# A change to a kernel

A Trainium2 kernel in raw Bass. Each change is traced through the code before it is run; then its result is given, and at the end why.

## The inputs

From the reference program:

~~~python
D_MODEL = 1024
BATCH = 1
SEQ = 256
DEPTH = 1
CHUNK = 64
D_MIX = D_MODEL
N_GROUPS = 4
GROUP_W = D_MIX // N_GROUPS
HEAD_DIM = 64
FOX_HEADS = GROUP_W // HEAD_DIM
FOX_DH = HEAD_DIM
Q_BLOCK = 128
FOX_BIAS_INIT = 2.0
GDN_HEADS = GROUP_W // HEAD_DIM
GDN_DK = HEAD_DIM
GDN_DV = HEAD_DIM
GDN_CONV = 4
HG_HEADS = GROUP_W // HEAD_DIM
HG_DK = HEAD_DIM
HG_DV = HEAD_DIM
HG_KW = HG_HEADS * HG_DK
GLA_HEADS = GROUP_W // HEAD_DIM
GLA_DV = HEAD_DIM
GLA_DK = HEAD_DIM // 2
GLA_KW = GLA_HEADS * GLA_DK
GLA_RANK = 16
GLA_NORM = 16.0
LA_BLOCK = 16
D_FF = ((8 * D_MODEL // 3 + 255) // 256) * 256
FFN_CONV = 3
EPS = 1e-6
IN_SIZES = (
    3 * GROUP_W, FOX_HEADS,
    3 * GROUP_W, GDN_HEADS, GDN_HEADS, GROUP_W,
    HG_KW, HG_KW, GROUP_W, GROUP_W,
    2 * GLA_KW, GROUP_W, GLA_RANK, GROUP_W,
)
IN_COLS = sum(IN_SIZES)
DEPTH_2 = 2
N_A_LAYERS = DEPTH_2 // 2
N_B_LAYERS = DEPTH_2 - N_A_LAYERS
CONV_WIDTH = 3
N_HEADS = 8
HEAD_DIM_2 = D_MODEL // (2 * N_HEADS)
def setup_inputs(seed=0):
    out = dict(first_inputs(seed))
    for name, value in second_inputs(seed + 1).items():
        if name != "x":
            out[name + "_2"] = value
    return out
def setup_inputs(seed=0):
    import zlib
    import numpy as np
    out = dict(_drawn_inputs(seed))
    spreads = {}
    factors = {'fox_b_f': 67.952, 'gla_b_gk': 3.324, 'ffn_conv_b': 2.87, 'g_pre_ple_2': 4.64}
    for name, (base, spread) in spreads.items():
        noise = np.random.default_rng([zlib.crc32(name.encode()), seed]).standard_normal(out[name].shape)
        drawn = base * np.exp(spread * noise) if base else spread * noise
        out[name] = jnp.asarray(drawn.astype(out[name].dtype))
    for name, factor in factors.items():
        out[name] = (out[name] * factor).astype(out[name].dtype)
    return out
~~~

## The kernel

This version passes the check below. Parts that the changes do not touch are left out, as marked.

~~~python
import math
from contextlib import ExitStack
import numpy as np
import concourse.bass as bass
from concourse import mybir
F = mybir.dt.float32
R = mybir.dt.float32r
I32 = mybir.dt.int32
ALU = mybir.AluOpType
ACT = mybir.ActivationFunctionType
AX = mybir.AxisListType.X
P = 128
# ... lines 13 to 15 left out
KC = D // P
BLK = 2048
RING = 3
# ... lines 19 to 25 left out
DH = 64
CHUNK = 64
GROUP = 256
TABLES = "natural_log_exp_and_others"
STEP = {}
# ... lines 31 to 33 left out
    STEP[_name] = N_BLOCKS
# ... lines 35 to 56 left out
for _name, _n in (("fox_b_f", 4), ("gdn_dt", 4), ("gdn_a_log", 4), ("fox_qn", 64), ("fox_kn", 64), ("fox_on", 64),
                  ("gdn_on", 64), ("hg_on", 64), ("gla_on", 64), ("b_gk", 128), ("lambda", 256)):
# ... lines 59 to 66 stand in the diff
    "gates_by_act": ("small_ready", "masks_rounded", "gates_exp", "gate_exps"),
    "gates_by_dve": ("gates_z", "gates_ready"),
# ... lines 69 to 77 left out
N_HEADS = 8
# ... lines 79 to 81 left out
def build(nc, weights, small_in, x_in, masks_in, ident_in, channel_in, row_in, w_gk_in, p_in, table_in,
          onehot_in, flip_in, out):
    bias_dram = nc.dram_tensor("bias_by_distance", (N_HEADS, N_DIST), F, kind="Internal").ap()
    with ExitStack() as ctx:
        sems = {}
        def sem(name):
            if name not in sems:
                sems[name] = ctx.enter_context(nc.semaphore(name))
            return sems[name]
        def sb(name, shape, dt=F):
            return ctx.enter_context(nc.sbuf_tensor(name, shape, dt))
        raw = sb("raw", [P, RING, BLK])
        w_hi = sb("w_hi", [P, RING, BLK], R)
        w_lo = sb("w_lo", [P, RING, BLK], R)
# ... lines 96 to 103 left out
        eps = sb("eps", [P, 1])
# ... lines 105 to 185 left out
        PS = ctx.enter_context(nc.psum_tensor("PS", [P, 8, 512], F))
        sq4 = xn.rearrange("p t n -> p (t n)").rearrange("p (b n) -> p b n", b=4)
# ... lines 188 to 196 left out
        z_gate = place([P, 2, TOK])
        z_up = place([P, 2, TOK])
# ... lines 199 to 208 left out
        sum_x = place([P, 512])
# ... lines 210 to 213 left out
        bias_t = place([P, N_HEADS, TOK])
        bias_rev = q_t
        flip = place([P, P])
        lg1 = [place([P, 2, TOK]) for _ in range(2)]
        lg0 = [place([P, 2, P]) for _ in range(2)]
# ... lines 219 to 222 left out
        lam = place([P, 8])
        att_stat = [place([P, 16]) for _ in range(2)]
        assert arena["at"] <= ARENA - 2 * KC * TOK
        sum_1 = sq[:, 0:512]
# ... lines 227 to 249 left out
        def pair_bank(t, h):
            bank, at = (h % 2, (t * 2 + h // 2) * P) if h < 4 else (h - 2, t * P)
            return PS[:, bank, at:at + P]
        def chunk_pair_bank(t, h, c):
            bank, at = (h % 2, (t * 2 + h // 2) * CHUNK) if h < 4 else (h - 2, t * CHUNK)
# ... lines 255 to 263 left out
        raw_loaded = [sem(f"raw_loaded{s}") for s in range(RING)]
        hi_ready, lo_ready, block_used = sem("hi_ready"), sem("lo_ready"), sem("block_used")
        bank_summed, x_chunk = sem("bank_summed"), sem("x_chunk")
        hi_chunk, lo_chunk = sem("hi_chunk"), sem("lo_chunk")
        def once(event):
            for group, events in ONCE.items():
                if event in events:
                    return sem(group), events.index(event) + 1
        def chunk_at(p, c):
            return KC * (p + (p > 5)) + c + 1
        block = ctx.enter_context(nc.Block())
        @block.sync
# ... lines 276 to 285 stand in the diff
            sp.dma_start(row[:, :], row_in.partition_broadcast(P)).then_inc(sem("mix_inputs"), 16)
            sp.dma_start(w_gk, w_gk_in).then_inc(sem("mix_inputs"), 16)
            sp.dma_start(masks, masks_in).then_inc(sem("mix_inputs"), 16)
            whole = (N_BLOCKS - RING) // RING
            with sp.Fori(1, 1 + whole) as i:
                for s in range(RING):
                    sp.wait_ge(lo_ready, RING * i + (s - RING + 1))
                    sp.dma_start(raw[:, s, :], weights[bass.ds(RING * i + (s - 1), 1)].rearrange("a p n -> (a p) n")) \
                        .then_inc(raw_loaded[s], 16)
            for n in range(RING + whole * RING, N_BLOCKS):
                sp.wait_ge(lo_ready, n - RING + 1)
                sp.dma_start(raw[:, n % RING, :], weights[n - 1]).then_inc(raw_loaded[n % RING], 16)
            for b in range(4):
                sp.wait_ge(x_chunk, 7 * KC + 2 * b + 2)
                sp.dma_start(out[:, 2 * b * TOK:(2 * b + 2) * TOK], x[:, 2 * b:2 * b + 2, :].rearrange("p k n -> p (k n)")) \
                    .then_inc(sem("stored"), 16)
            sp.wait_ge(sem("stored"), 16 * 4)
        @block.gpsimd
        def _(pool):
            own, count = sem("pool_own"), [0]
            def link(ins):
# ... lines 307 to 348 stand in the diff
                return pe.matmul(o, lhs, rhs, start=start, stop=stop)
# ... lines 350 to 356 stand in the diff
                    if f == 1:
# ... lines 358 to 363 stand in the diff
                            o = PS[:, bank, f * TOK:(f + 1) * TOK]
# ... lines 365 to 378 left out
            def columns_by_chunk(p, n0, banks, operand):
                a_hi, a_lo = operand
                for k in range(KC):
                    for lo in range(2):
                        pe.wait_ge(lo_chunk if lo else hi_chunk, chunk_at(p, k))
                        for j, bank in enumerate(banks):
                            slot = (n0 + j) % RING
# ... lines 386 to 397 left out
            def channel_rows(n0, slot, operand, k0, first, final, bank_of=lambda c: c // 2, signal=True, at_chunk=None):
# ... lines 399 to 410 left out
                    if final and signal and c in (1, 3, 5):
                        last.then_inc(bank_summed, 1)
# ... lines 413 to 419 stand in the diff
                if by_token:
                    for t in range(TT):
                        for half in range(2):
                            at = half * TOK + t * P
# ... lines 424 to 460 left out
            def first_columns():
                block_ready(0)
                for k in range(KC):
                    for lo in range(2):
                        pe.wait_ge(lo_chunk if lo else hi_chunk, k + 1)
# ... lines 466 to 468 left out
                        last = add(o, w_hi[:, 0, at], a[:, k, :], k == 0 and lo == 0, k == KC - 1 and lo == 1)
                        if k == KC - 1 and lo == 1:
                            last.then_inc(block_used, 1)
# ... lines 472 to 477 stand in the diff
                            o = PS[:, 5, f * TOK:(f + 1) * TOK]
                            last = add(o, w_hi[:, 1, at], a[:, k, :], k == 0 and f == 0 and lo == 0, k == KC - 1 and lo == 1)
                            if lo == 0:
                                add(o, w_lo[:, 1, at], a[:, k, :])
                last.then_inc(block_used, 1)
# ... lines 483 to 764 left out
                def triple(n, at, pairs_done, odd, first=False):
                    bank = 6 if odd else 4
                    pe.wait_ge(sem("gate_read"), pairs_done)
                    columns(n, slot(at), bank, (h_hi, h_lo))
                    pe.wait_ge(sem("up_read"), pairs_done)
                    columns(n + 1, slot(at + 1), bank + 1, (h_hi, h_lo))
                    pe.wait_ge(sem("hidden_split"), pairs_done)
                    channel_rows(n + 2, slot(at + 2), hid[odd], 0, first, False)
# ... lines 773 to 829 left out
            last.then_inc(sem("bias_flipped"), 1)
            def logits(h):
                pe.wait_ge(sem("kq_read"), (3, 4, 6, 8)[h // 2])
# ... lines 833 to 838 left out
                last.then_inc(sem("logits"), 1)
            def turn_weights(h):
                if h == 0:
                    pe.wait_ge(sem("bias_copied"), 1)
                if h == 6:
                    pe.wait_ge(sem("logits_read"), 8)
                if 2 <= h < 6:
                    pe.wait_ge(sem("att_copied"), h - 1)
                pe.wait_ge(sem("att_weights"), h + 1)
                bank = h % 2 if h < 6 else h
                for j in range(3):
# ... lines 850 to 856 stand in the diff
                if j == 1:
                    pe.wait_ge(sem("heads_normed"), 1)
# ... lines 859 to 862 left out
                    last = add(o[:, P:TOK], v_tok[:, 1, h * P:(h + 1) * P], at_wt[:, h % 4, 2, :], False, True)
# ... lines 864 to 901 stand in the diff
                if j == 2:
                    heads_mean(3)
# ... lines 904 to 908 left out
        def _(act):
            own, count = sem("act_own"), [0]
            def mark(ins):
                count[0] += 1
                ins.then_inc(own, 1)
            def link(ins):
                mark(ins)
                act.wait_ge(own, count[0])
            def split(n, slot, lap, steady=True):
                act.wait_ge(raw_loaded[slot], 16 * lap)
                if steady:
                    act.wait_ge(block_used, n - (RING - 1))
                act.activation(w_hi[:, slot, :], raw[:, slot, :], ACT.Copy).then_inc(hi_ready, 1)
            def ahead(n):
                if n + 2 < N_BLOCKS:
                    split(n + 2, (n + 2) % RING, (n + 2) // RING + 1, n + 2 >= RING)
            def prepare(p):
                hi = act_hi if PREP[p] == "kv" else h_hi
                for b in range(4):
                    if p == 0:
                        act.wait_ge(sem(f"x_loaded{b}"), 16)
                    for c in (2 * b, 2 * b + 1):
                        if p:
# ... lines 932 to 939 stand in the diff
                at = 0
                for part in parts:
                    n = part.shape[1]
                    mark(act.activation(part, PS[:, bank, at:at + n], ACT.Ln, scale=1.0 / D, bias=eps[:, :]))
# ... lines 944 to 958 left out
            def rstd_y(q):
                act.wait_ge(sem("y_ms"), q + 1)
                link(act.activation(r_y, PS[:, 7, 0:TOK], ACT.Ln, scale=1.0 / D, bias=eps[:, :]))
                act.activation(r_y, r_y, ACT.Exp, scale=-0.5).then_inc(sem("y_rstd"), 1)
            def mixed_hi(banks):
                for b in banks:
                    act.wait_ge(sem("mixed_turned"), b + 1)
                    act.activation(flat(act_hi[:, 2 * b:2 * b + 2, :]), PS[:, 4 + b, :], ACT.Copy).then_inc(sem("mixed_hi"), 1)
            flat = lambda v: v.rearrange("p u n -> p (u n)")
            act.preload_act_table_set(TABLES)
            act.wait_ge(sem("gains_loaded"), 16)
# ... lines 970 to 975 stand in the diff
            def gates():
                act.wait_ge(sem("mix_inputs"), 48)
                act.wait_ge(sem("small_turned"), 1)
                act.activation(small.rearrange("p t n -> p (t n)"), PS[:, 1, 0:TT * SMALL], ACT.Copy) \
# ... lines 980 to 1119 left out
            for n, what in enumerate(MIX_ORDER):
# ... lines 1121 to 1137 left out
                elif what not in CHANNEL_MAJOR:
                    act.wait_ge(block_used, n + 1)
                    for t in range(TT):
                        ins = act.activation(tokm[:, t, TOKM[what], :], bank[:, t * GROUP:(t + 1) * GROUP], ACT.Copy,
                                             scale=r_1_col[:, 2 * t:2 * t + 1])
# ... lines 1143 to 1158 left out
            def ffn(f, p):
# ... lines 1160 to 1170 left out
                def gate(q):
                    act.wait_ge(sem("gate_read"), q + (PAIRS * f + 1))
                    last_tap(y_gate, z_gate, q, 0, sem("gate_last_tap"))
                def up(q):
                    act.wait_ge(sem("gate_convolved"), q + (PAIRS * f + 1))
                    act.activation(s_gate, y_gate, ACT.Silu).then_inc(sem("gate_silu"), 1)
                    act.wait_ge(sem("up_read"), q + (PAIRS * f + 1))
                    last_tap(y_up, z_up, q, 1, sem("up_last_tap"))
                def hid_part(q, odd):
                    act.wait_ge(sem("hidden_ready"), q + (PAIRS * f + 1))
                    act.activation(hid[odd][0], hidden, ACT.Copy).then_inc(sem("hidden_hi"), 1)
                def triple(q, n_base, step, i, odd):
                    split_of(n_base + 2, step, i)
                    gate(q)
                    split_of(n_base + 3, step, i)
                    up(q)
                    split_of(n_base + 4, step, i)
                    act.wait_ge(block_used, n_base + 3 + step * i)
                    hid_part(q, odd)
# ... lines 1190 to 1207 stand in the diff
                act.preload_act_table_set(TABLES)
                ahead(n0 + 31)
# ... lines 1210 to 1213 left out
            for i in range(4):
# ... lines 1215 to 1225 left out
                act.activation(act_hi[:, 2 * i:2 * i + 2, :], hidden, ACT.Copy).then_inc(sem("sc_hi"), 1)
# ... lines 1227 to 1229 left out
            act.activation(bias_row, PS[0:N_HEADS, 5, 0:N_DIST], ACT.Copy).then_inc(sem("bias_rows"), 1)
            squares_of_y(2, 0, STEP["sc_out"] + 4)
            rstd_y(0)
            prepare(3)
            def ffn_and_ple(layer, p, q):
# ... lines 1235 to 1245 stand in the diff
                ahead(n + 2)
# ... lines 1247 to 1263 stand in the diff
                at, n = (512 * part, 512) if part < 3 else (1536 + 256 * (part - 3), 256)
                act.activation(sq4.rearrange("p b n -> p (b n)")[:, at:at + n], flat(prod)[:, at:at + n], ACT.Square) \
# ... lines 1266 to 1271 stand in the diff
                act.wait_ge(sem("logits_read"), h + 1)
                a, l1, l0 = att_stat[h % 2], lg1[h % 2], lg0[h % 2]
# ... lines 1274 to 1277 left out
                ins.then_inc(sem("att_exp"), 1)
            def copy_weights(h):
                act.wait_ge(sem("att_turned"), h + 1)
                if h >= 4:
                    act.wait_ge(sem("heads_out"), h // 2 - 1)
                bank = h % 2 if h < 6 else h
                act.activation(flat(at_wt[:, h % 4, :, :]), PS[:, bank, 0:384], ACT.Copy).then_inc(sem("att_copied"), 1)
            def values(j):
                idx = ATT_ORDER.index(("v", j))
                act.wait_ge(block_used, a0 + idx + 1)
                for t in range(TT):
                    ins = act.activation(v_tok[:, t, 256 * j:256 * j + 256], PS[:, ATT_BANK[idx], t * 256:(t + 1) * 256], ACT.Copy,
                                         scale=r_x[:, TOK + 2 * t:TOK + 2 * t + 1])
                ins.then_inc(sem("v_read"), 1)
            def head_squares(j):
                act.wait_ge(sem("heads_out"), j + 1)
                act.activation(sq4[:, j, :], PS[:, (2, 2, 5, 4)[j], :], ACT.Square).then_inc(sem("head_squares"), 1)
# ... lines 1295 to 1360 stand in the diff
            rstd_y(3)
            prepare(6)
            ffn_and_ple(1, 6, 4)
        @block.vector
        def _(dve):
            own, count = sem("dve_own"), [0]
            def mark(ins):
                count[0] += 1
                ins.then_inc(own, 1)
            def settle():
                dve.wait_ge(own, count[0])
            def link(ins):
                mark(ins)
                settle()
# ... lines 1375 to 1377 left out
            tt, ts, stt = dve.tensor_tensor, dve.tensor_scalar, dve.scalar_tensor_tensor
            def split(n, slot):
                dve.wait_ge(hi_ready, n + 1)
                tt(w_lo[:, slot, :], raw[:, slot, :], w_hi[:, slot, :].bitcast(F), ALU.subtract).then_inc(lo_ready, 1)
            def ahead(n):
                if n + 2 < N_BLOCKS:
                    split(n + 2, (n + 2) % RING)
            pair = lambda b: PS[:, b, :].rearrange("p (c n) -> p c n", c=2)
            def chunk_lo(p, c):
                hi, lo = (act_hi, act_lo) if PREP[p] == "kv" else (h_hi, h_lo)
# ... lines 1388 to 1393 stand in the diff
                    tt(act_lo[:, 2 * b:2 * b + 2, :], pair(4 + b), act_hi[:, 2 * b:2 * b + 2, :].bitcast(F), ALU.subtract) \
                        .then_inc(sem("mixed_split"), 1)
# ... lines 1396 to 1406 stand in the diff
            tt(small_t, PS[0:SMALL, 7, 0:TOK], r_1[0:SMALL, :], ALU.mult).then_inc(sem("proj_bank_read0"), 1)
            def sigmoid_rest(v):
                link(ts(v, v, 1.0, None, ALU.add))
# ... lines 1410 to 1447 left out
            def gdn_taps(s, n):
# ... lines 1449 to 1453 left out
                for d in range(1, 4):
                    for f in range(2):
                        dst = chm[:, 2 * s + f, d:TOK]
# ... lines 1457 to 1726 left out
            def add_residual(u, n_used):
# ... lines 1728 to 1740 left out
                chunk_lo(u + 1, 3)
                update(6)
# ... lines 1743 to 1749 stand in the diff
                    if half is None:
                        tt(y_scaled[b], y(b), units(r_y, 2), ALU.mult).then_inc(scaled, 1)
                    else:
                        tt(y_scaled[b][:, half, :], y(b)[:, half, :], r_y, ALU.mult).then_inc(scaled, 1)
# ... lines 1754 to 1757 left out
                lo = (lambda c: chunk_lo(u + 1, c)) if u < 7 else (lambda c: None)
# ... lines 1759 to 1765 left out
                lo(0)
                lo(1) if banks_first else update(2)
                scale(3) if banks_first else lo(1)
# ... lines 1769 to 1774 stand in the diff
                if banks_first:
                    lo(3)
# ... lines 1777 to 1782 left out
                lo(4)
                update(6)
                lo(5)
# ... lines 1786 to 1791 stand in the diff
                link(tt(sum_y, sq4[:, 0, :], sq4[:, 1, :], ALU.add))
                dve.wait_ge(sem("y_squares"), 5 * q + 3)
                tt(sum_y, sum_y, sq4[:, 2, :], ALU.add).then_inc(done, 1)
# ... lines 1795 to 1804 left out
            def ffn(f, p):
# ... lines 1806 to 1809 left out
                def read(z, bank, done, q, n_used):
                    dve.wait_ge(block_used, n_used)
                    tt(z, pair(bank), units(r_x[:, 0:TOK], 2), ALU.mult).then_inc(done, 1)
                    dve.wait_ge(done, q + (PAIRS * f + 1))
                def gate(q):
                    dve.wait_ge(sem("gate_last_tap"), q + (PAIRS * f + 1))
                    older_taps(y_gate, z_gate, lambda tap: 2 * q + (conv + tap * 2 * FT),
                               (sem("first_taps"), 4 * q + (4 * PAIRS * f + 2))).then_inc(sem("gate_convolved"), 1)
                def up(q):
                    dve.wait_ge(sem("up_last_tap"), q + (PAIRS * f + 1))
                    older_taps(y_up, z_up, lambda tap: 2 * q + (conv + tap * 2 * FT + FT),
                               (sem("first_taps"), 4 * q + (4 * PAIRS * f + 4))).then_inc(sem("up_convolved"), 1)
                    dve.wait_ge(sem("up_convolved"), q + (PAIRS * f + 1))
                    dve.wait_ge(sem("gate_silu"), q + (PAIRS * f + 1))
                    tt(hidden, s_gate, y_up, ALU.mult).then_inc(sem("hidden_ready"), 1)
                def hid_part(q, odd):
                    dve.wait_ge(sem("hidden_hi"), q + (PAIRS * f + 1))
                    tt(hid[odd][1], hidden, hid[odd][0].bitcast(F), ALU.subtract).then_inc(sem("hidden_split"), 1)
                def triple(q, n_base, step, i, odd):
                    bank = 6 if odd else 4
                    split_of(n_base + 2, step, i)
                    read(z_gate, bank, sem("gate_read"), q, n_base + 1 + step * i)
                    gate(q)
                    split_of(n_base + 3, step, i)
                    read(z_up, bank + 1, sem("up_read"), q, n_base + 2 + step * i)
                    up(q)
                    split_of(n_base + 4, step, i)
                    hid_part(q, odd)
                ahead(n0)
# ... lines 1839 to 1859 stand in the diff
                ahead(n0 + 31)
            ffn(0, 1)
            add_residual(1, STEP["ffn0"] + 3 * PAIRS)
# ... lines 1863 to 1892 left out
            add_post(2, 0, pair)
            def ffn_and_ple(layer, p, q):
                ffn(1 + layer, p)
# ... lines 1896 to 1903 stand in the diff
                row = p + 1
                def read(b, half=None):
                    c = 2 * b + 1 if half is None else 2 * b + half
# ... lines 1907 to 1911 left out
                    ins.then_inc(sem("ple_z"), 1)
# ... lines 1913 to 1927 left out
                read(3, 1)
                product(3, 0)
                product(3, 1)
# ... lines 1931 to 1936 stand in the diff
                    .then_inc(lo_chunk, 1)
            def lambda_sums():
# ... lines 1939 to 1941 left out
                dve.tensor_reduce(lam[:, 0:2], lj, AX, ALU.add).then_inc(sem("lambda_sums"), 1)
            def lambda_minus():
                dve.wait_ge(sem("lambda_exps"), 1)
                link(tt(lam[:, 2:3], lam[:, 1:2], lam[:, 0:1], ALU.subtract))
                link(ts(lam[:, 3:4], lam[:, 2:3], -LAMBDA_INIT, None, ALU.add))
            a0 = STEP["att"]
            def keys(j):
                idx = ATT_ORDER.index(("k", j))
                dve.wait_ge(block_used, a0 + idx + 1)
                tt(k_t[:, 2 * j:2 * j + 2, :], pair(ATT_BANK[idx]), units(r_x[:, 0:TOK], 2), ALU.mult).then_inc(sem("kq_read"), 1)
            def queries(j):
                idx = ATT_ORDER.index(("q", j))
                dve.wait_ge(block_used, a0 + idx + 1)
                stt(q_t[:, 2 * j:2 * j + 2, :], pair(ATT_BANK[idx]), DH ** -0.5, units(r_x[:, 0:TOK], 2), ALU.mult, ALU.mult) \
                    .then_inc(sem("kq_read"), 1)
# ... lines 1957 to 1962 stand in the diff
                    dve.tensor_tensor_reduce(l1[:, m, :], PS[:, 6 + m, 0:TOK], bias_t[:, h, :], -1.0, 3.0e38, ALU.add, ALU.min,
                                             a[:, m:m + 1])
# ... lines 1965 to 1980 stand in the diff
                    .then_inc(sem("att_weights"), 1)
            def head_norm(j):
                dve.wait_ge(sem("head_rstd"), j + 1)
                stt(q_t[:, 2 * j:2 * j + 2, :], pair((2, 2, 5, 4)[j]), 1.0 - LAMBDA_INIT,
                    sq4[:, j, :].rearrange("p (c n) -> p c n", c=2), ALU.mult, ALU.mult).then_inc(sem("heads_normed"), 1)
            def head_lo(j):
# ... lines 1987 to 1993 stand in the diff
            keys(0)
# ... lines 1995 to 2049 stand in the diff
            add_post(5, 3, pair)
            ffn_and_ple(1, 6, 4)
# ... lines 2052 to 2078 left out
        for part in (1, 2, 0):
            blocks.append(column_block(w, part * D + 256 * i))
    rows_of(a["w_sc_out_2"][0])
    for layer in range(2):
# ... lines 2083 to 2124 left out
    add = {"fox_add": c <= r, "gdn_add": same & (c <= r)}
# ... lines 2126 to 2155 left out
~~~

## The check

Each version is built for the chip and then run in the instruction-level simulator with its race detector on. The run must end, and the outputs must be finite and agree with the reference within bounds. A version can fail by a data race, a semaphore race, a deadlock, NaN or inf, wrong values, a read of memory that it has not written, or a refusal by the build. The simulator fills memory that was never written with NaN and refuses most reads of bytes that still belong to an earlier tile. The race detector takes semaphore waits and drains, with what follows from them, as order. Queue order serves between TensorE's matmuls and transposes, except in the row-tile case below; on another engine it does not order a compute instruction's write after an earlier compute instruction's read, whatever the distance. It also counts as data races, when nothing orders them, two engines on one PSUM bank and 32-partition quadrant, reads included; two matmuls from different row tiles of one tiling mode into one bank and quadrant; and two Pool instructions in which different Q7 cores both read or both write the same 16 partitions, the cores being counted from each operand's start partition. A wait on an engine's compute instruction covers its earlier compute instructions. Most reads of SBUF or PSUM bytes last written under another tensor's name are refused, padding included.

## Change 1, to the kernel above

~~~diff
--- before.py
+++ after.py
@@ -59,8 +59,8 @@
     ROW[_name] = N_ROW
     N_ROW += _n
 PREP = ("norm1", "norm2", "pre_mix0", "pre_ffn0", "pre_ple0", "kv", "pre_ffn1", "pre_ple1")
-ATT_ORDER = (("k", 0), ("k", 1), ("q", 0), ("q", 1), ("v", 0), ("k", 2), ("q", 2), ("v", 1),
-             ("k", 3), ("q", 3), ("v", 2), ("v", 3))
+ATT_ORDER = (("k", 0), ("k", 1), ("q", 0), ("q", 1), ("k", 2), ("q", 2), ("v", 0), ("k", 3), ("q", 3),
+             ("v", 1), ("v", 2), ("v", 3))
 ATT_BANK = (4, 5, 7, 4, 5, 4, 5, 4, 5, 4, 5, 4)
 T_PARTS = 5
 ONCE = {
@@ -276,10 +276,11 @@
         def _(sp):
             sp.dma_start(channel[:, 0:KC], channel_in[:, 0:KC]).then_inc(sem("gains_loaded"), 16)
             sp.dma_start(raw[:, 0, 0:KC * SMALL], small_in).then_inc(raw_loaded[0], 16)
+            sp.dma_start(raw[:, 1, 0:BLK // 2], weights[0][:, 0:BLK // 2]).then_inc(sem("half_loaded"), 16)
             for b in range(4):
                 sp.dma_start(x[:, 2 * b:2 * b + 2, :], x_in[:, 2 * b:2 * b + 2, :]).then_inc(sem(f"x_loaded{b}"), 16)
-                if b == 1:
-                    sp.dma_start(raw[:, 1, :], weights[0]).then_inc(raw_loaded[1], 16)
+                if b == 0:
+                    sp.dma_start(raw[:, 1, BLK // 2:BLK], weights[0][:, BLK // 2:BLK]).then_inc(raw_loaded[1], 16)
             sp.dma_start(raw[:, 2, :], weights[1]).then_inc(raw_loaded[2], 16)
             sp.dma_start(ident[:, :], ident_in).then_inc(sem("ident_and_channel"), 16)
             sp.dma_start(channel[:, KC:N_PC], channel_in[:, KC:N_PC]).then_inc(sem("ident_and_channel"), 16)
@@ -307,42 +308,22 @@
                 count[0] += 1
                 ins.then_inc(own, 1)
                 pool.wait_ge(own, count[0])
-            def sum_squares(p, dst):
-                pool.wait_ge(sem("x_squares"), 4 * p + 2)
-                link(pool.tensor_tensor(dst, sq4[:, 0, :], sq4[:, 1, :], ALU.add))
-                pool.wait_ge(sem("x_squares"), 4 * p + 3)
-                link(pool.tensor_tensor(dst, dst, sq4[:, 2, :], ALU.add))
-                pool.wait_ge(sem("x_squares"), 4 * p + 4)
-                pool.tensor_tensor(dst, dst, sq4[:, 3, :], ALU.add).then_inc(sem("x_sum"), 1)
             pool.memset(eps[:, :], EPS).then_inc(once("eps_set")[0], 1)
             pool.memset(ones[:, :], 1.0).then_inc(once("ones_set")[0], 1)
             pool.memset(zeros_r[:, :].bitcast(F), 0.0).then_inc(once("zeros")[0], 1)
-            sum_squares(0, sum_1)
             pool.wait_ge(sem("mix_done"), 1)
             pool.dma_start(flip, flip_in).then_inc(sem("bias_loaded"), 16)
             link(pool.memset(table, NEG))
             pool.dma_start(table[0:BIAS_ROWS - 1, :], table_in).then_inc(sem("table_loaded"), 16)
             pool.dma_start(onehot, onehot_in).then_inc(sem("table_loaded"), 16)
             pool.dma_start(p_tok, p_in[0]).then_inc(sem("p_loaded"), 16)
-            sum_squares(1, sum_x)
-            sum_squares(2, sum_x)
             pool.wait_ge(sem("bias_rows"), 1)
             pool.dma_start(bias_dram, bias_row).then_inc(sem("bias_stored"), 16)
             pool.wait_ge(sem("bias_stored"), 16)
             toeplitz = bass.AP(tensor=bias_dram.tensor, offset=0, ap=[[1, P], [N_DIST, N_HEADS], [1, TOK]])
             pool.dma_start(bias_rev, toeplitz).then_inc(sem("bias_loaded"), 16)
-            sum_squares(3, sum_x)
             pool.wait_ge(sem("p_split"), 1)
             pool.dma_start(p_tok, p_in[1]).then_inc(sem("p_loaded"), 16)
-            sum_squares(4, sum_x)
-            sum_squares(5, sum_x)
-            for h in range(N_HEADS):
-                a, l1, l0 = att_stat[h % 2], lg1[h % 2], lg0[h % 2]
-                pool.wait_ge(sem("att_recip"), h + 1)
-                pool.tensor_scalar(l1[:, 0, :], l1[:, 0, :], a[:, 8:9], None, ALU.mult)
-                pool.tensor_scalar(l0[:, 0, :], l0[:, 0, :], a[:, 10:11], None, ALU.mult).then_inc(sem("att_scaled"), 1)
-            sum_squares(6, sum_x)
-            sum_squares(7, sum_x)
         @block.tensor
         def _(pe):
             def mm(o, lhs, rhs, start=True, stop=True):
@@ -350,7 +331,7 @@
             def block_ready(n):
                 pe.wait_ge(hi_ready, n + 1)
                 pe.wait_ge(lo_ready, n + 1)
-            def columns(n0, slot, bank, operand, channel_major=True, middle=()):
+            def columns(n0, slot, bank, operand, channel_major=True, middle=(), chunks=None):
                 block_ready(n0)
                 a_hi, a_lo = operand
                 for f in range(2):
@@ -358,6 +339,8 @@
                         for piece in middle:
                             piece()
                     for k in range(KC):
+                        if chunks is not None and f == 0:
+                            pe.wait_ge(lo_chunk, chunks + k)
                         if channel_major:
                             at = k * 256 + f * P
                             ws_hi, ws_lo = w_hi[:, slot, at:at + P], w_lo[:, slot, at:at + P]
@@ -413,7 +396,7 @@
                 last.then_inc(block_used, 1)
             def mean_of_x(p, bank, total, by_token=False):
                 if p == 0:
-                    pe.wait_ge(*once("ones_set"))
+                    pe.wait_ge(*once("zeros"))
                 pe.wait_ge(sem("x_sum"), p + 1)
                 for half in range(2):
                     last = add(PS[:, bank, 0:TOK], ones[:, :], total[:, half * TOK:(half + 1) * TOK], half == 0, half == 1)
@@ -472,6 +455,8 @@
                         if lo == 0:
                             add(o, w_lo[:, 0, at], a[:, k, :])
                         if k == 0 and lo == 0:
+                            pe.wait_ge(sem("half_split"), 2)
+                        if k == KC // 2 and lo == 0:
                             block_ready(1)
                         for f in range(2):
                             at = slice(k * 256 + f * P, k * 256 + (f + 1) * P)
@@ -850,7 +835,7 @@
                     last = pe.transpose(PS[:, bank, j * P:(j + 1) * P], at_w[h % 2][:, (2, 0, 1)[j], :], ident[:, :])
                 last.then_inc(sem("att_turned"), 1)
             head_bank = (2, 2, 5, 4)
-            mean_bank = (3, 3, 3, 5)
+            mean_bank = (3, 3, 6, 7)
             def heads_out(j):
                 pe.wait_ge(sem("v_read"), max(j + 1, (0, 0, 3, 4)[j]))
                 pe.wait_ge(sem("att_copied"), 2 * j + 2)
@@ -864,38 +849,35 @@
                 last.then_inc(sem("heads_out"), 1)
             def heads_mean(j):
                 pe.wait_ge(sem("head_squares"), j + 1)
-                if j == 3:
-                    pe.wait_ge(sem("heads_normed"), 3)
+                if j >= 2:
+                    pe.wait_ge(sem("att_copied"), 5 + j)
                 mm(PS[:, mean_bank[j], :], ones[:, :], sq4[:, j, :]).then_inc(sem("head_ms"), 1)
             n0 = STEP["att"]
             columns_by_chunk(5, n0, (4, 5), (act_hi, act_lo))
             mean_of_x(5, 6, sum_x, True)
             pieces = {3: [lambda: logits(0)], 4: [lambda: logits(1)], 5: [lambda: logits(2), lambda: turn_weights(0)],
-                      6: [lambda: logits(3), lambda: turn_weights(1)], 7: [lambda: turn_weights(2), lambda: heads_out(0)],
-                      8: [lambda: logits(4), lambda: turn_weights(3), lambda: heads_mean(0)],
-                      9: [lambda: logits(5), lambda: heads_out(1)],
-                      10: [lambda: logits(6), lambda: turn_weights(4), lambda: heads_mean(1)],
-                      11: [lambda: logits(7), lambda: turn_weights(5), lambda: heads_out(2)]}
-            bank_read = {3: ("kq_read", 1), 4: ("kq_read", 2), 5: ("kq_read", 4), 6: ("v_read", 1), 7: ("kq_read", 5),
-                         8: ("kq_read", 6), 9: ("v_read", 2), 10: ("kq_read", 7), 11: ("kq_read", 8)}
+                      6: [lambda: logits(3), lambda: turn_weights(1)],
+                      7: [lambda: logits(4), lambda: turn_weights(2), lambda: heads_out(0)],
+                      8: [lambda: logits(5), lambda: turn_weights(3), lambda: heads_mean(0)],
+                      9: [lambda: logits(6), lambda: turn_weights(4)],
+                      10: [lambda: logits(7), lambda: turn_weights(5), lambda: heads_out(1)],
+                      11: [lambda: turn_weights(6), lambda: heads_mean(1), lambda: heads_out(2)]}
+            bank_read = {3: ("kq_read", 1), 4: ("kq_read", 2), 5: ("kq_read", 4), 6: ("kq_read", 5), 7: ("kq_read", 6),
+                         8: ("v_read", 1), 9: ("kq_read", 7), 10: ("kq_read", 8), 11: ("v_read", 2)}
             for j, (what, _) in enumerate(ATT_ORDER):
                 if j < 2:
                     continue
                 if j in bank_read:
                     pe.wait_ge(sem(bank_read[j][0]), bank_read[j][1])
-                if j == 2:
-                    pe.wait_ge(lo_chunk, chunk_at(6, 0) - 1)
                 columns(n0 + j, (n0 + j) % RING, ATT_BANK[j], (h_hi, h_lo) if what == "q" else (act_hi, act_lo),
-                        what != "v", pieces.get(j, ()))
-            heads_mean(2)
+                        what != "v", pieces.get(j, ()), chunk_at(5, 0) + KC if j == 2 else None)
             def first_out(c):
                 if c == 4:
-                    turn_weights(6)
-                if c == 6:
-                    pe.wait_ge(sem("head_rstd"), 3)
+                    turn_weights(7)
+                if c == 7:
+                    heads_mean(2)
             def second_out(c):
                 if c == 4:
-                    turn_weights(7)
                     heads_out(3)
             for j, hook in enumerate((first_out, second_out, None, None)):
                 n = STEP["att_out"] + j
@@ -932,8 +914,9 @@
                             act.wait_ge(x_chunk, KC * (p - 1) + c + 1)
                         act.activation(hi[:, c, :], x[:, c, :], ACT.Identity, scale=ch(PREP[p], c)).then_inc(hi_chunk, 1)
                     act.activation(sq4[:, b, :], flat(x[:, 2 * b:2 * b + 2, :]), ACT.Square).then_inc(sem("x_squares"), 1)
-                    if p == 0 and b == 1:
-                        split(1, 1, 1, False)
+                    if p == 0 and b == 0:
+                        act.wait_ge(raw_loaded[1], 16)
+                        act.activation(w_hi[:, 1, BLK // 2:BLK], raw[:, 1, BLK // 2:BLK], ACT.Copy).then_inc(hi_ready, 1)
             def rstd_x(p, bank, dst, squared=None):
                 act.wait_ge(sem("x_ms"), p + 1)
                 parts = dst if isinstance(dst, tuple) else (dst,)
@@ -970,6 +953,8 @@
             act.wait_ge(raw_loaded[0], 16)
             act.activation(w_hi[:, 0, 0:KC * SMALL], raw[:, 0, 0:KC * SMALL], ACT.Copy).then_inc(hi_ready, 1)
             act.wait_ge(*once("eps_set"))
+            act.wait_ge(sem("half_loaded"), 16)
+            act.activation(w_hi[:, 1, 0:BLK // 2], raw[:, 1, 0:BLK // 2], ACT.Copy).then_inc(sem("half_split"), 1)
             prepare(0)
             split(2, 2, 1, False)
             rstd_x(0, 6, (r_1, r_1_col))
@@ -1190,18 +1175,24 @@
                 ahead(n0)
                 ahead(n0 + 1)
                 rstd_x(p, 0, r_x[:, 0:TOK])
+                ahead(n0 + 2)
                 gate(0)
-                ahead(n0 + 2)
+                ahead(n0 + 3)
                 up(0)
+                ahead(n0 + 4)
                 hid_part(0, 0)
-                ahead(n0 + 3)
                 gate(1)
+                ahead(n0 + 5)
                 up(1)
+                ahead(n0 + 6)
                 hid_part(1, 1)
                 if f:
                     act.wait_ge(sem("p_loaded"), 16 * f)
                     act.activation(p_hi, p_tok, ACT.Copy).then_inc(sem("p_hi"), 1)
-                triple(2, n0 + 4, 0, 0, 0)
+                gate(2)
+                up(2)
+                act.wait_ge(block_used, n0 + 7)
+                hid_part(2, 0)
                 with act.Fori(1, 5) as i:
                     triple(2 * i + 1, n0 + 1, 6, i, 1)
                     triple(2 * i + 2, n0 + 4, 6, i, 0)
@@ -1235,11 +1226,11 @@
                 ffn(1 + layer, p)
                 squares_of_y(p, q, STEP[f"ffn{1 + layer}"] + 3 * PAIRS)
                 rstd_y(q)
+                n = STEP[f"ple_gate{layer}"]
+                ahead(n - 1)
                 prepare(p + 1)
-                n = STEP[f"ple_gate{layer}"]
                 act.wait_ge(block_used, n)
                 act.activation(proj_67, PS[:, 7, :], ACT.Copy).then_inc(sem("proj_copied"), 1)
-                ahead(n - 1)
                 ahead(n)
                 ahead(n + 1)
                 rstd_x(p + 1, 7, r_x[:, 0:TOK])
@@ -1247,17 +1238,14 @@
                 ahead(n + 3)
                 done = sem("gate_sigmoid")
                 z = (s_gate, hidden, y_gate, y_up)
-                for b in range(4):
-                    for half in range(1 if b < 3 else 2):
-                        act.wait_ge(sem("ple_z"), 5 * layer + b + half + 1)
-                        v = flat(z[b]) if b < 3 else z[b][:, half, :]
-                        act.activation(v, v, ACT.Sigmoid).then_inc(done, 1)
-                    if b == 2:
-                        product_squares(layer, q + 1, 0)
-                    if b == 3:
-                        act.preload_act_table_set(TABLES)
-                        for part in range(1, 5):
-                            product_squares(layer, q + 1, part)
+                for part in range(5):
+                    act.wait_ge(sem("ple_z"), 5 * layer + part + 1)
+                    v = flat(z[part]) if part < 3 else z[3][:, part - 3, :]
+                    act.activation(v, v, ACT.Sigmoid).then_inc(done, 1)
+                    if part:
+                        product_squares(layer, q + 1, part - 1)
+                product_squares(layer, q + 1, 4)
+                act.preload_act_table_set(TABLES)
                 rstd_y(q + 1)
             def product_squares(layer, q, part):
                 act.wait_ge(sem("ple_product"), 5 * layer + part + 1)
@@ -1266,6 +1254,8 @@
                     .then_inc(sem("y_squares"), 1)
             ffn_and_ple(0, 3, 1)
             prepare(5)
+            a0 = STEP["att"]
+            ahead(a0)
             for c in range(KC):
                 act.activation(h_hi[:, c, :], x[:, c, :], ACT.Identity, scale=ch("pre_mix1", c)).then_inc(hi_chunk, 1)
             def soften(h):
@@ -1295,66 +1285,64 @@
             def head_rstd(j):
                 act.wait_ge(sem("head_ms"), j + 1)
                 s = sq4[:, j, :]
-                link(act.activation(s, PS[:, (3, 3, 3, 5)[j], :], ACT.Ln, scale=1.0 / P, bias=eps[:, :]))
+                link(act.activation(s, PS[:, (3, 3, 6, 7)[j], :], ACT.Ln, scale=1.0 / P, bias=eps[:, :]))
                 act.activation(s, s, ACT.Exp, scale=-0.5).then_inc(sem("head_rstd"), 1)
             def head_hi(j):
                 if j == 0:
-                    act.wait_ge(block_used, a0 + 10)
+                    act.wait_ge(block_used, a0 + 9)
                 act.wait_ge(sem("heads_normed"), j + 1)
                 act.activation(h_hi[:, 2 * j:2 * j + 2, :], q_t[:, 2 * j:2 * j + 2, :], ACT.Identity, scale=ch("subln")) \
                     .then_inc(sem("heads_hi"), 1)
-            a0 = STEP["att"]
-            ahead(a0)
-            act.wait_ge(sem("bias_flipped"), 1)
-            act.activation(flat(bias_t), PS[:, 0:4, :].rearrange("p b n -> p (b n)"), ACT.Copy).then_inc(sem("bias_copied"), 1)
             ahead(a0 + 1)
             rstd_x(5, 6, r_x)
             ahead(a0 + 2)
-            ahead(a0 + 3)
+            act.wait_ge(sem("bias_flipped"), 1)
+            act.activation(flat(bias_t), PS[:, 0:4, :].rearrange("p b n -> p (b n)"), ACT.Copy).then_inc(sem("bias_copied"), 1)
             act.wait_ge(sem("lambda_sums"), 1)
             act.activation(lam[:, 0:2], lam[:, 0:2], ACT.Exp).then_inc(sem("lambda_exps"), 1)
+            ahead(a0 + 3)
             ahead(a0 + 4)
             soften(0)
             ahead(a0 + 5)
-            values(0)
             soften(1)
             copy_weights(0)
             ahead(a0 + 6)
             soften(2)
             copy_weights(1)
+            values(0)
             ahead(a0 + 7)
             soften(3)
             copy_weights(2)
             head_squares(0)
             ahead(a0 + 8)
-            values(1)
             soften(4)
             copy_weights(3)
+            ahead(a0 + 9)
             head_rstd(0)
-            ahead(a0 + 9)
             soften(5)
-            head_squares(1)
+            copy_weights(4)
+            values(1)
             ahead(a0 + 10)
             soften(6)
-            copy_weights(4)
-            head_rstd(1)
             head_hi(0)
+            copy_weights(5)
+            head_squares(1)
+            values(2)
             ahead(a0 + 11)
-            values(2)
             soften(7)
-            copy_weights(5)
+            copy_weights(6)
             head_squares(2)
-            head_hi(1)
             values(3)
             ahead(a0 + 12)
+            head_rstd(1)
+            head_hi(1)
+            copy_weights(7)
             head_rstd(2)
-            copy_weights(6)
+            ahead(a0 + 13)
             head_hi(2)
-            ahead(a0 + 13)
-            copy_weights(7)
             head_squares(3)
+            head_rstd(3)
             ahead(a0 + 14)
-            head_rstd(3)
             head_hi(3)
             ahead(a0 + 15)
             squares_of_y(5, 3, STEP["att_out"] + 4)
@@ -1388,6 +1376,13 @@
                 dve.wait_ge(hi_chunk, chunk_at(p, c))
                 stt(lo[:, c, :], x[:, c, :], ch(PREP[p], c), hi[:, c, :].bitcast(F), ALU.mult, ALU.subtract) \
                     .then_inc(lo_chunk, 1)
+            def sum_of_x(p, dst):
+                dve.wait_ge(sem("x_squares"), 4 * p + 2)
+                link(tt(dst, sq4[:, 0, :], sq4[:, 1, :], ALU.add))
+                dve.wait_ge(sem("x_squares"), 4 * p + 3)
+                link(tt(dst, dst, sq4[:, 2, :], ALU.add))
+                dve.wait_ge(sem("x_squares"), 4 * p + 4)
+                tt(dst, dst, sq4[:, 3, :], ALU.add).then_inc(sem("x_sum"), 1)
             def mixed_lo(banks):
                 for b in banks:
                     dve.wait_ge(sem("mixed_hi"), b + 1)
@@ -1396,11 +1391,17 @@
             dve.wait_ge(hi_ready, 1)
             tt(w_lo[:, 0, 0:KC * SMALL], raw[:, 0, 0:KC * SMALL], w_hi[:, 0, 0:KC * SMALL].bitcast(F), ALU.subtract) \
                 .then_inc(lo_ready, 1)
-            for c in range(4):
+            dve.wait_ge(sem("half_split"), 1)
+            tt(w_lo[:, 1, 0:BLK // 2], raw[:, 1, 0:BLK // 2], w_hi[:, 1, 0:BLK // 2].bitcast(F), ALU.subtract) \
+                .then_inc(sem("half_split"), 1)
+            chunk_lo(0, 0)
+            chunk_lo(0, 1)
+            dve.wait_ge(hi_ready, 2)
+            tt(w_lo[:, 1, BLK // 2:BLK], raw[:, 1, BLK // 2:BLK], w_hi[:, 1, BLK // 2:BLK].bitcast(F), ALU.subtract) \
+                .then_inc(lo_ready, 1)
+            for c in range(2, KC):
                 chunk_lo(0, c)
-            split(1, 1)
-            for c in range(4, KC):
-                chunk_lo(0, c)
+            sum_of_x(0, sum_1)
             split(2, 2)
             dve.wait_ge(sem("x_rstd"), 1)
             dve.wait_ge(block_used, 1)
@@ -1743,7 +1744,8 @@
                 update(7)
                 for c in range(4, KC):
                     chunk_lo(u + 1, c)
-            def add_post(u, q, y, banks_first=False):
+                sum_of_x(u + 1, sum_x)
+            def add_post(u, q, y, banks_first=False, between=None):
                 scaled, done = sem("y_scaled"), [T_PARTS * q]
                 dve.wait_ge(sem("y_rstd"), q + 1)
                 def scale(b, half=None):
@@ -1769,6 +1771,8 @@
                 if banks_first:
                     update(2)
                 update(3)
+                if between is not None:
+                    ahead(between)
                 if not banks_first:
                     scale(2)
                 lo(2)
@@ -1786,6 +1790,8 @@
                 update(7)
                 lo(6)
                 lo(7)
+                if u < 7:
+                    sum_of_x(u + 1, sum_x)
             def sum_of_y(q):
                 done = sem("y_sum")
                 dve.wait_ge(sem("y_squares"), 5 * q + 2)
@@ -1839,21 +1845,28 @@
                 ahead(n0 + 1)
                 dve.wait_ge(sem("x_rstd"), p + 1)
                 read(z_gate, 4, sem("gate_read"), 0, n0 + 1)
+                ahead(n0 + 2)
                 gate(0)
                 read(z_up, 5, sem("up_read"), 0, n0 + 2)
-                ahead(n0 + 2)
+                ahead(n0 + 3)
                 up(0)
+                read(z_gate, 6, sem("gate_read"), 1, n0 + 3)
+                ahead(n0 + 4)
                 hid_part(0, 0)
-                ahead(n0 + 3)
-                read(z_gate, 6, sem("gate_read"), 1, n0 + 3)
                 gate(1)
                 read(z_up, 7, sem("up_read"), 1, n0 + 4)
+                ahead(n0 + 5)
                 up(1)
+                read(z_gate, 4, sem("gate_read"), 2, n0 + 5)
                 hid_part(1, 1)
                 if f:
                     dve.wait_ge(sem("p_hi"), f)
                     tt(p_lo, p_tok, p_hi.bitcast(F), ALU.subtract).then_inc(sem("p_split"), 1)
-                triple(2, n0 + 4, 0, 0, 0)
+                gate(2)
+                ahead(n0 + 6)
+                read(z_up, 5, sem("up_read"), 2, n0 + 6)
+                up(2)
+                hid_part(2, 0)
                 with dve.Fori(1, 5) as i:
                     triple(2 * i + 1, n0 + 1, 6, i, 1)
                     triple(2 * i + 2, n0 + 4, 6, i, 0)
@@ -1896,8 +1909,8 @@
                 sum_of_y(q)
                 n = STEP[f"ple_gate{layer}"]
                 ahead(n - 2)
-                add_post(p, q, pair, True)
-                for j in range(4):
+                add_post(p, q, pair, True, n - 1)
+                for j in range(1, 4):
                     ahead(n - 1 + j)
                 z = (s_gate, hidden, y_gate, y_up)
                 dve.wait_ge(sem("x_rstd"), p + 2)
@@ -1931,6 +1944,7 @@
                 ahead(n + 3)
                 add_post(row, q + 1, lambda b: prod[:, 2 * b:2 * b + 2, :])
             ffn_and_ple(0, 3, 1)
+            ahead(STEP["att"])
             for c in range(KC):
                 dve.wait_ge(hi_chunk, chunk_at(5, c) + KC)
                 stt(h_lo[:, c, :], x[:, c, :], ch("pre_mix1", c), h_hi[:, c, :].bitcast(F), ALU.mult, ALU.subtract) \
@@ -1957,6 +1971,8 @@
             def head(h):
                 a, l1, l0 = att_stat[h % 2], lg1[h % 2], lg0[h % 2]
                 dve.wait_ge(sem("logits"), h + 1)
+                if h >= 2:
+                    dve.wait_ge(sem("att_weights"), h - 1)
                 if h == 0:
                     dve.wait_ge(sem("bias_copied"), 1)
                 for m in range(2):
@@ -1965,16 +1981,16 @@
                     ins = dve.tensor_tensor_reduce(l0[:, m, :], PS[:, 6 + m, TOK:TOK + P], bias_t[:, h, P:TOK], -1.0, 3.0e38,
                                                    ALU.add, ALU.min, a[:, 2 + m:3 + m])
                 ins.then_inc(sem("logits_read"), 1)
-            def normalise(h):
-                a = att_stat[h % 2]
-                dve.wait_ge(sem("att_exp"), h + 1)
-                link(dve.reciprocal(a[:, 8:12], a[:, 4:8]))
-                tt(a[:, 9:12:2], a[:, 9:12:2], lam[:, 3:4].to_broadcast([P, 2]), ALU.mult).then_inc(sem("att_recip"), 1)
             def combine(h):
                 a, l1, l0 = att_stat[h % 2], lg1[h % 2], lg0[h % 2]
-                dve.wait_ge(sem("att_scaled"), h + 1)
+                dve.wait_ge(sem("att_exp"), h + 1)
                 if h >= 2:
                     dve.wait_ge(sem("att_turned"), h - 1)
+                link(dve.reciprocal(a[:, 8:12], a[:, 4:8]))
+                mark(tt(a[:, 9:12:2], a[:, 9:12:2], lam[:, 3:4].to_broadcast([P, 2]), ALU.mult))
+                mark(ts(l1[:, 0, :], l1[:, 0, :], a[:, 8:9], None, ALU.mult))
+                mark(ts(l0[:, 0, :], l0[:, 0, :], a[:, 10:11], None, ALU.mult))
+                settle()
                 w1 = at_w[h % 2][:, 0:2, :].rearrange("p a n -> p (a n)")
                 stt(w1, l1[:, 1, :], a[:, 9:10], l1[:, 0, :], ALU.mult, ALU.add)
                 stt(at_w[h % 2][:, 2, :], l0[:, 1, :], a[:, 11:12], l0[:, 0, :], ALU.mult, ALU.add) \
@@ -1987,7 +2003,6 @@
                 dve.wait_ge(sem("heads_hi"), j + 1)
                 stt(h_lo[:, 2 * j:2 * j + 2, :], q_t[:, 2 * j:2 * j + 2, :], ch("subln"), h_hi[:, 2 * j:2 * j + 2, :].bitcast(F),
                     ALU.mult, ALU.subtract).then_inc(sem("heads_split"), 1)
-            ahead(a0)
             lambda_sums()
             ahead(a0 + 1)
             dve.wait_ge(sem("x_rstd"), 6)
@@ -1995,55 +2010,47 @@
             keys(1)
             ahead(a0 + 2)
             queries(0)
+            lambda_minus()
             ahead(a0 + 3)
-            lambda_minus()
             head(0)
             queries(1)
-            normalise(0)
             ahead(a0 + 4)
+            head(1)
+            keys(2)
             combine(0)
-            head(1)
-            normalise(1)
             ahead(a0 + 5)
+            head(2)
+            queries(2)
             combine(1)
-            head(2)
-            keys(2)
-            normalise(2)
             ahead(a0 + 6)
+            head(3)
             combine(2)
-            head(3)
-            queries(2)
-            normalise(3)
             ahead(a0 + 7)
+            head(4)
+            keys(3)
             combine(3)
             ahead(a0 + 8)
-            head(4)
-            keys(3)
-            normalise(4)
-            head_norm(0)
-            ahead(a0 + 9)
-            combine(4)
             head(5)
             queries(3)
-            normalise(5)
+            combine(4)
+            ahead(a0 + 9)
+            head_norm(0)
+            head(6)
+            combine(5)
             ahead(a0 + 10)
-            combine(5)
-            head(6)
+            head_lo(0)
+            head(7)
+            combine(6)
+            ahead(a0 + 11)
+            combine(7)
+            ahead(a0 + 12)
             head_norm(1)
-            head_lo(0)
-            normalise(6)
-            ahead(a0 + 11)
-            combine(6)
-            head(7)
             head_lo(1)
-            normalise(7)
-            ahead(a0 + 12)
-            combine(7)
             head_norm(2)
+            ahead(a0 + 13)
             head_lo(2)
-            ahead(a0 + 13)
+            head_norm(3)
             ahead(a0 + 14)
-            head_norm(3)
             head_lo(3)
             sum_of_y(3)
             ahead(a0 + 15)
~~~

### Trace

1. Hunks in order.
 - `ATT_ORDER`: k2, q2, v0 and later blocks change place; `ATT_BANK` stays.
 - SP: block 0 of `weights` arrives in slot 1 as two halves, on `half_loaded` and `raw_loaded[1]`.
 - Pool: `sum_squares` and the `att_scaled` loop go.
 - PE: `columns` gains `chunks`; `mean_of_x` waits for `zeros`; `first_columns` waits for `half_split` 2, then `block_ready(1)` at k=4. `mean_bank` becomes (3,3,6,7), with new `pieces`, `bank_read`, `first_out` and `second_out`.
 - ACT: half splits, earlier `ahead` in the FFN and PLE, interleaved sigmoid and squares, a new attention order.
 - DVE: half splits, `sum_of_x`, `between`, FFN order, `combine` absorbing `normalise`, a new attention order.

2. Half block. `first_columns` indexes `k * 256 + f * P`, so k=0..3 lie in columns 0..1023, which is `0:BLK // 2`. ACT raises `half_split` to 1; DVE waits for 1, subtracts and raises it to 2; PE waits for 2 at k=0. Can another increment meet DVE's wait? DVE's own comes after it, so no. The second half gives `hi_ready` 2 and `lo_ready` 2, and PE takes `block_ready(1)` at k=4. SP's refill of slot 1 waits for `lo_ready` 2, a later DVE instruction than the first-half subtract. This closes.

3. Sums moved to DVE. `x_sum` is now raised by DVE only: p=0 in the prologue, then `add_residual(1, ...)` gives 2, `add_post(2,0)` gives 3, `add_post(3,1)` 4, row 4 gives 5, `add_post(5,3)` 6, `add_post(6,4)` 7; `u < 7` excludes the last. The call for p=1 is in left-out lines, presumably `add_residual(0, ...)`. Does DVE overwrite `sum_x` while PE reads it? The printed DVE parts wait for `x_rstd` of the same p (`p + 1`, `p + 2`, 6) before the next sum, and `rstd_x` follows `x_ms`. In the PLE, `sq4` is overwritten by ACT only after later DVE events such as `ple_product`, which cover the sum. `ones` was ordered by `ones_set`; `zeros` is a later Pool memset. Closed for printed lines.

4. FFN prologue. `ahead(n0+2)` to `ahead(n0+6)` split n0+4..n0+8, what `triple(2, ...)` split before; the first looped triple starts at n0+1+2+6 = n0+9. ACT's `ahead(n0+5)` needs block n0+4, whose bank 4 is freed by DVE's first gate read, already issued. Does `read(z_gate, 6, ..., 1)` overwrite `z_gate` too soon? It follows `up(0)`, which waits for `up_convolved`, a later DVE event than `gate(0)`'s taps, and ACT's tap was awaited through `gate_last_tap`. ACT's rewrite of `y_gate` waits for `gate_read` 2, after `up(0)` waited for `gate_silu` 1. `hidden` is rewritten in `up(1)` after `hid_part(0)` and a `read` that waits on DVE's own result. Closed.

5. PLE. Sigmoid of part r precedes the wait for product r-1, whose sigmoid was issued one trip earlier, so the printed `read(3, 1)`, `product(3, 0)`, `product(3, 1)` cannot be starved by it; the earlier DVE lines are left out. `between` = n-1 splits block n+1, and ACT's `ahead(n - 1)` now precedes `prepare(p + 1)`, needing blocks through n-2. No cycle appears.

6. Attention projections. `chunks` = chunk_at(5,0)+8 = 49, so k=7 waits for 56, the old value. `kq_read` counts k0,k1,q0,q1,k2,q2,k3,q3 as 1..8; `logits` needs (3,4,6,8), which fits. `bank_read`: j=6, bank 5 held k2, count 5; j=8, bank 5 held v0, `v_read` 1; j=11, bank 4 held v1, `v_read` 2. All fit. `heads_out(2)` in bank 5 waits for `v_read` 3 (v2).

7. Softmax buffers. `head(h)` waits for `att_weights` h-1, so `combine(h-2)` has released `l1`, `l0` and `a`. In `combine` the reciprocal is linked, and the three products are settled before the `stt`. At j=9, `turn_weights(4)` needs `combine(4)`, which needs q3 (j=8) and logits 5 (j=8). At j=11, `heads_mean(1)` needs `head_squares(1)`, which ACT issues after j=10's `heads_out(1)`. No deadlock.

8. Mean banks 6 and 7. `heads_mean(2)` waits for `att_copied` 7 and `heads_mean(3)` for 8, so `copy_weights(6)` and `(7)` have read those banks; `logits_read` 8 was awaited in `turn_weights(6)`. Closed.

9. Output projection into banks 0..3. `channel_rows` has `bank_of=lambda c: c // 2`, and `add_post(5, 3, pair)` reads PS banks 0..3, so c=4,5 go to bank 2 and c=6,7 to bank 3. Who still reads them? Banks 0 and 1: `copy_weights(4)` and `(5)`, and `heads_out(2)` waits for `att_copied` 6, so they are free.

10. Bank 2 holds `heads_out(1)`, read by DVE `head_norm(1)`. Formerly `turn_weights(6)` at c==4 waited for `att_weights` 7, and `head_norm(1)` preceded `combine(6)`, which ordered the read. Now c==4 calls `turn_weights(7)`, waiting for `att_weights` 8; DVE runs `combine(7)`, `ahead(a0 + 12)`, then `head_norm(1)`. The awaited increment comes before the read.

11. Bank 3 holds `heads_mean(1)`, read by ACT's Ln in `head_rstd(1)`. Formerly `pe.wait_ge(sem("head_rstd"), 3)` stood at c==6; it is deleted. The change moves only means 2 and 3 off bank 3. ACT issues `head_rstd(1)` after `ahead(a0 + 12)`, which waits for `block_used` a0+12, the end of j=11, so the Ln runs while PE is in the first output block.

12. Could something else order them? `block_ready(a0+12)` needs `lo_ready` a0+13, from `ahead(a0 + 10)`, before `head_norm(1)`. The first block's rows are chunks 0 and 1, which need `heads_split` 1 from `head_lo(0)`, again before it. The c==7 hook `heads_mean(2)` comes after the writes at c=4..6, and `att_copied` 7 and `head_squares` 3 precede `head_rstd(1)` on ACT. The lines making the `channel_rows` call are left out; a wait for `heads_split` 2 there would close this, but the old explicit guards suggest none. The Trainium skill's PSUM page says two engines on one bank and quadrant collide, and is to be guarded by bank.

13. Ranking: the unordered PE writes to banks 2 and 3 against DVE's `head_norm(1)` and ACT's `head_rstd(1)` are the one fault found, present in the order relation whatever the timing. Other reorderings closed. The forecast is a data race on PSUM in the first output block of the attention.

Verdict before the run: it fails with a data race (chance of passing: 12 in 100).

### Result

The version failed with a data race.

~~~text
PsumBankConflict: PSUM bank conflict (core 0): PE WRITE(PS) and the earlier Activation READ(PS) both use PSUM bank 3, partitions 0-31, and nothing orders them: the earlier instruction is Activation instruction #553 and engine PE is only synchronized with Activation instructions through #547.
Prior Instruction I-7814 : ACT Activation wait:S[head_ms]>=2 out=[dt.float32@xn_set+512:[[2048, 128], [1, 512]]] in=[dt.float32@PS_set+1536:[[4096, 128], [1, 512]], dt.float32@eps_set:[[1, 128], [1, 1]], 0.0078125, 0] func=ActivationFunctionType.Ln  update:S[act_own]++1
Current Instruction I-5416 :  PE Matmult out=[dt.float32@PS_set+1536:[[4096, 128], [1, 256]]] in=[dt.float32r@h_hi_set:[[2048, 128], [1, 256]], dt.float32r@w_hi_set+2816:[[6144, 128], [1, 128]]] start_tensor_calc=True stop_tensor_calc=False tile_size=(128, 128) tile_position=(0, 0) 
~~~

## Trying a fix

Step 11 found this: I-7814, Activation #553, is `head_rstd(1)`'s Ln reading bank 3; I-5416 is the first output block's c=6 matmul, with PE synchronized only through #547. Step 10's bank 2 read by `head_norm(1)` needs ordering too, so one wait at c==4 serves both.

~~~diff
--- before.py
+++ after.py
@@ -875,4 +875,5 @@
                 if c == 4:
                     turn_weights(7)
+                    pe.wait_ge(sem("heads_normed"), 2)
                 if c == 7:
                     heads_mean(2)
~~~

`heads_normed` 2 follows the bank 2 read in `head_norm(1)`, which itself waited for `head_rstd` 2, after the bank 3 Ln. Both reads then precede the writes from c=4 on. No deadlock appears: ACT's `ahead(a0 + 12)` needs only `block_used` a0+12, and neither side of this chain needs `att_turned` 8 or later. The remaining risk is a fault hidden later, in the output blocks or the second layer's FFN and PLE. Chance of passing: 84 in 100.

The patched version passed the check.

The passing run confirms that `heads_normed` 2 at c==4 closes the bank 3 conflict, and shows no further fault; the patched version was not run on a chip. The patch cures the fault. The c=4 and c=5 writes go to bank 2, which `head_norm(1)` reads, so they may not overlap that read in any case. A `head_rstd` 2 wait at c==6 would order bank 3 alone. "needs only `block_used` a0+12" is false: that split also waits for `raw_loaded`.

## Why change 1 failed

The deciding rule, in the check, is that two engines may not use one PSUM bank and quadrant unordered. Before the change the `head_rstd` 3 wait at c==6 protected the bank 3 read, and `head_norm(1)` standing before `combine(6)` protected bank 2. That second order also covered the bank 3 read of mean 1, since `head_norm(1)` waits for `head_rstd` 2; the change took away both. The Trainium skill's PSUM page says hardware does not arbitrate: it raises `PSUM_COLLISION` and spoils reads, and an early write would replace the mean.

The trace in hindsight. Steps 10 and 11 decided it, one for each bank.

Step 1 has a false detail in "and later blocks change place": v2 and v3 keep their places, 10 and 11, in `ATT_ORDER`.

Step 4 is false in "split n0+4..n0+8, what `triple(2, ...)` split before". The old `ahead(n0 + 2)` and `ahead(n0 + 3)` split n0+4 and n0+5; the triple had n0+6 to n0+8.

Step 11 has a false detail in "moves only means 2 and 3 off bank 3": the old `mean_bank` was (3, 3, 3, 5), so only mean 2 leaves bank 3, and mean 3 moves from bank 5 to bank 7. The conclusion about mean 1 stands.

Step 12 guessed about the unseen `channel_rows` call; for bank 3 the message settles that no wait there closes it. Step 3's p=1 sum and step 5's starvation check leaned on left-out lines.

The bank 2 pair of step 10 is not named by the message, and no run tested it alone. It is likely real, and the patched version orders it through `heads_normed` 2.

To carry over. When a change moves a PSUM reader later on its engine, or deletes or replaces a wait that guarded its bank, find the next writer of that bank on another engine and check that some wait before it rests, directly or through other waits, on an increment that is ordered after the read.
